# A change to a kernel

A Trainium2 kernel in Tile for eight cores. Each change is traced through the code before it is run; then its result is given, and at the end why.

## The inputs

From the reference program:

~~~python
D_MODEL = 1024
BATCH = 1
SEQ = 256
DEPTH = 2
GRID_W = 64
CTX_LEN = 256
N_EVEN = (DEPTH + 1) // 2
N_ODD = DEPTH // 2
EPS = 1e-6
ROPE_BASE = 10000.0
CHUNK = 128
Q_BLOCK = 128
RET_HEADS = 8
RET_DK = 64
RET_DV = 64
RET_WIDTH = RET_HEADS * RET_DV
SSD_HEADS = 8
SSD_HEADDIM = 64
SSD_INNER = SSD_HEADS * SSD_HEADDIM
SSD_GROUPS = 2
SSD_STATE = 128
SSD_CONV = 5
CONV_CH = SSD_INNER + 2 * SSD_GROUPS * SSD_STATE
IN0_SPLITS = [RET_WIDTH, 2 * RET_WIDTH, 3 * RET_WIDTH, 4 * RET_WIDTH, 4 * RET_WIDTH + SSD_INNER, 4 * RET_WIDTH + SSD_INNER + CONV_CH]
IN0_WIDTH = 4 * RET_WIDTH + SSD_INNER + CONV_CH + 2 * SSD_HEADS
MIX0_WIDTH = RET_WIDTH + SSD_INNER
MLA_HEADS = 16
QK_NOPE = 64
QK_ROPE = 32
V_HEAD = 64
KV_RANK = 256
Q_RANK = 768
IN1_WIDTH = Q_RANK + KV_RANK + QK_ROPE
MLA_WIDTH = MLA_HEADS * V_HEAD
_FF_CEIL = -(-8 * D_MODEL // 3)
D_FF = -(-_FF_CEIL // 256) * 256
kernel_name = 'hybrid_retention_ssd_mla_prefix_dit'
~~~

## The kernel

This version passes the check below. Parts that the changes do not touch are left out, as marked.

~~~python
import numpy as np
import ml_dtypes
import concourse.bass as bass
from concourse import mybir
from contextlib import ExitStack
ALL = ("core_a", "core_b", "hbm")
GROUPS = [list(range(8))]
A = mybir.ActivationFunctionType
O = mybir.AluOpType
X = mybir.AxisListType.X
BF = mybir.dt.bfloat16
HF = mybir.dt.float16
F32 = mybir.dt.float32
EPS = 1e-6
SM = 96.0**-0.5
LNEXP = "natural_log_exp_and_others"
SILU = "silu_and_others"
RSQRT = "abs_reciprocal_sqrt_and_small"
TAGS = {
    "wo0": "W16", "wmo": "W16", "wmi": "WMI", "oall2": "WMI",
    "wg0": "WG", "wg1": "WG", "wu0": "WU", "wu1": "WU",
    "wa1": "E1", "ag0c": "E1", "ag1": "E1",
    "wa2": "E2", "ag0l": "E2", "part1": "E2",
    "aT": "E0", "part0c": "E0", "red1": "E0",
    "labc": "L4", "red0c": "L4",
    "wa0": "A4", "part0l": "A4",
    "red0l": "diag",
    "ofin": "xo", "hid0c": "H", "hid1": "H", "rcvQ": "L4x", "mAg": "L4x", "wkp": "A4",
    "pexp0": "wB", "pexp1": "wC", "pexp2": "wqk", "pexp3": "wsel",
    "sz": "wB", "pT0": "Dm", "pT1": "e2", "pT2": "mret", "pT3": "mrx",
    "wqn": "M", "wqp": "PR", "osend": "PSx", "oall": "PRx",
    "kn": "sgz", "vv": "conv2", "qn": "raw0", "qp": "raw1",
}
def input_shard_spec():
    return {
# ... lines 36 to 38 left out
        "c_ctx": (ALL,),
        "w_ada": (None, ALL, None),
        "w_ffn_gate": (None, None, ALL),
        "w_ffn_up": (None, None, ALL),
# ... lines 43 to 50 left out
def rope_angles(rot_dim):
    t = np.arange(256)
    n = rot_dim // 4
    inv = 10000.0 ** (-np.arange(n, dtype=np.float32) / n)
    ang = np.concatenate([(t // 64)[:, None] * inv, (t % 64)[:, None] * inv], -1).astype(np.float32)
    return np.cos(ang).T, np.sin(ang).T
def f16_consts():
    t = np.arange(128)[:, None]
    i = np.arange(128)[None, :]
    masks = np.zeros((128, 128))
    masks[64:, 64:] = 1.0 / 512
    swap = (t ^ 32) == i
    return np.concatenate([np.eye(128), np.full((128, 128), 1.0 / 1024), i >= t, i <= t, masks, swap], 1).astype(np.float16)
# ... lines 64 to 78 left out
def kernel(tc, ins, outs):
# ... lines 80 to 85 left out
    with ExitStack() as es:
# ... lines 87 to 91 left out
        ET = mybir.EngineType
        es.enter_context(tc.manual_schedule(engines={ET.Activation, ET.SP, ET.Pool, ET.PE, ET.DVE}))
        def ps(shape, dt=F32, name="p"):
            return pp.tile(shape, dt, tag="ps", name=name)
        class _SB:
            def tile(self, shape, dt, name):
                return sbp.tile(shape, dt, name=name, tag=TAGS.get(name, name))
        sb = _SB()
        V, S, G = nc.vector, nc.scalar, nc.gpsimd
# ... lines 101 to 103 left out
        def gate(inst, *on):
            for o in on:
                tc.add_manual_dep(inst.ins, o.ins.name, sync_dep)
        def dma(out, in_, eng=None):
            return (eng or nc.sync).dma_start(out=out, in_=in_)
        def load(shape, dt, src, name, eng=None):
            t = sb.tile(shape, dt, name=name)
            dma(t[:], src, eng)
            return t
        class Exchanges:
            def __init__(self, outs_, n):
                self.stack = es.enter_context(ExitStack())
                self.cc = self.stack.enter_context(tc.collective(replica_groups=GROUPS, shared_outs=[o[:] for o in outs_], sems=n))
                self.free = iter(self.cc.sems)
            def send(self, out, in_, **pattern):
                sem = next(self.free)
                return sem, self.cc.remote_dma_broadcast_einops(out, in_, remote_sem=sem, **pattern), out
            def gather(self, out, in_):
                return self.send(out, in_, repeat="R p f -> S p R f")
            def scatter(self, out, in_):
                return self.send(out, in_, rearrange="R p S f -> S p R f")
            def receive(self, sent):
                for sem, inc, out in sent:
                    self.cc.wait_inc(sem, inc, acquire=[out])
            def close(self):
                self.stack.close()
        def warm(n):
            p = ps([128, 512], name="pwarm")
            for i in range(n):
                mm(p[:], ident, wrm[:], start=True, stop=True)
        xo = sb.tile([64, 1024], BF, name="xo")
# ... lines 135 to 137 left out
        cond = sb.tile([128, 2], BF, name="cond")
        dma(cond[:, 0:1], ins["c_ctx"][:].rearrange("(p o) -> p o", o=1), G)
        dma(cond[:, 1:2], ins["c"][0].rearrange("(p o) -> p o", o=1), G)
        mAg = sb.tile([128, 8, 32], F32, name="mAg")
        aT = sb.tile([128, 8, 512], HF, name="aT")
# ... lines 143 to 147 left out
        brow = sb.tile([48, 2, 128], BF, name="brow")
        dma(brow[:], ins["b_ada"][:, :].rearrange("l (t p) -> t l p", p=128), S)
        par = sb.tile([128, 8], BF, name="par")
# ... lines 151 to 158 left out
        wtm = sb.tile([128, 8, 130], BF, name="wtm")
        load_tm = lambda i: dma(wtm[:, :, 64 * i : 64 * i + 64], win[:, :, bass.ds(pid * 64 + 1024 + 512 * i, 64)])
        c_one = sb.tile([128, 1], F32, name="c_one")
        G.memset(c_one[:], 1.0)
        c_l8 = sb.tile([128, 1], F32, name="c_l8")
        G.memset(c_l8[:], float(np.log(0.125)))
        epst = sb.tile([128, 3], F32, name="epst")
# ... lines 166 to 168 left out
        epsS = sb.tile([128, 1], F32, name="epsS")
        G.memset(epsS[0:64, :], 1.0)
        G.memset(epsS[64:128, :], EPS)
        Dm = sb.tile([128, 2, 256], F32, name="Dm")
        G.iota(Dm[:], [[-128, 2], [1, 256]], 0, -1, allow_small_or_imprecise_dtypes=True)
        raw = []
        for c in range(3):
            r_ = sb.tile([128, 2, 260], HF, name=f"raw{c}")
# ... lines 177 to 179 left out
        onesF = sb.tile([128, 128], HF, name="onesF")
        G.memset(onesF[:], 1.0)
        wrm = sb.tile([128, 512], HF, name="wrm")
        G.memset(wrm[:], 0.0)
        sc = sb.tile([128, 2], F32, name="sc")
        scb = sb.tile([128, 2], HF, name="scb")
        def ada(pa, t0, w, ntile, w0=0):
            for t in range(ntile):
                mm(pa[:, t0 + t, :], w[:, 128 * (w0 + t) : 128 * (w0 + t) + 128], scb[:], start=True, stop=True)
        def rms_bcast(sq_list, T, eps, name, dt=F32):
            p = ps([128, T], name="prms")
            for i, s_ in enumerate(sq_list):
                mm(p[:], ones, s_, start=i == 0, stop=i == len(sq_list) - 1)
            r = sb.tile([128, T], dt, name=name)
            act(r[:], p[:], A.Abs_reciprocal_sqrt, bias=eps)
            return r
        ss = sb.tile([64, 2], F32, name="ss")
        sqj = sb.tile([64, 1024], BF, name="sqj")
        act(sqj[:, 0:512], xo[:, 0:512], A.Square, accum_out=ss[:, 0:1])
        V.tensor_tensor_reduce(sqj[:, 512:1024], xo[:, 512:1024], xo[:, 512:1024], 1.0 / 1024, EPS, O.mult, O.add, ss[:, 1:2])
        rt = sb.tile([64, 1], F32, name="rt")
        act(rt[:], ss[:, 0:1], A.Ln, scale=1.0 / 1024, bias=ss[:, 1:2])
        act(rt[:], rt[:], A.Exp, scale=-0.5)
        act(sc[:], cond[:], A.Exp, scale=-1.0)
        xn = sb.tile([64, 1024], HF, name="xn")
        xsnd = sb.tile([128, 8, 64], HF, name="xsnd")
# ... lines 206 to 208 left out
        for hf in range(2):
            pxs.append(ps([128, 4, 64], HF, name="pxs"))
            for d in range(4):
                nc.tensor.transpose(pxs[hf][:, d, :], xn[:, 512 * hf + 128 * d : 512 * hf + 128 * d + 128], ident[0:64, 0:64])
        V.tensor_scalar(sc[:], sc[:], 1.0, None, O.add)
        V.reciprocal(sc[:], sc[:])
        V.tensor_tensor(scb[:], sc[:], cond[:], O.mult)
        V.tensor_copy(xsnd[:, 0:4, :], pxs[0][:])
        pA = ps([128, 16, 2], name="padaA")
        ada(pA, 0, wa0, 16)
        act(xsnd[:, 4:8, :], pxs[1][:], A.Copy)
        mA = sb.tile([128, 16, 2], F32, name="mA")
        V.tensor_copy(mA[:], pA[:])
        idb = sb.tile([64, 64], BF, name="idb")
# ... lines 223 to 229 left out
        hT = sb.tile([128, 8, 64], F32, name="hT")
        hT_i = act(hT[:], pxo[:], A.Copy)
        warm(11)
        bT = sb.tile([128, 96], F32, name="bT")
        V.tensor_copy(bT[:], pbr[:])
        V.tensor_scalar(bT[:, 8:16], bT[:, 8:16], 1.0, None, O.add)
        xv = xsnd[:].rearrange("p d (s i) -> p (d s) i", s=2)
        av = [aT[:, 4 * h : 4 * h + 4, :].rearrange("p d (s r i) -> p (d s) r i", s=2, r=8) for h in range(2)]
# ... lines 238 to 244 left out
        wqk = sb.tile([128, 8, 128], BF, name="wqk")
        gate(load_tm(0), hT_i)
        load_tm(1)
        dma(wqk[:, :, 0:64], win[:, :, bass.ds(pid * 64, 64)])
        dma(wqk[:, :, 64:128], win[:, :, bass.ds(pid * 64 + 512, 64)])
        cwr = sb.tile([6, 384], BF, name="cwr")
        cwv = ins["ssd_conv_w"][0]
        cbv = ins["ssd_conv_b"][0].rearrange("(o c) -> o c", o=1)
        for rows, src in ((slice(0, 5), cwv), (slice(5, 6), cbv)):
            n = rows.stop - rows.start
            dma(cwr[rows, 0:128].rearrange("p (a c) -> p a c", a=2), src[:, bass.ds(pid * 64, 64)].unsqueeze(1).to_broadcast([n, 2, 64]))
            dma(cwr[rows, 128:384].rearrange("p (a c) -> p a c", a=2), src[:, 512:1024].rearrange("p (a c) -> p a c", a=2)[:, :, bass.ds(grp * 128, 128)])
        wB = load([128, 8, 128], BF, win[:, :, bass.ds(grp * 128 + 3072, 128)], "wB")
        cb = load([128, 640], HF, cb_d[:, 128:768], "cb")
        ones, triu, tril, maskS, swap = (cb[:, 128 * i : 128 * i + 128] for i in range(5))
        rp = load([128, 768], HF, rp_d[:], "rp")
        cosR, sinR, tabQ = (rp[:, 256 * i : 256 * i + 256] for i in range(3))
        wC = load([128, 8, 128], BF, win[:, :, bass.ds(grp * 128 + 3328, 128)], "wC")
        wxz = sb.tile([128, 8, 128], BF, name="wxz")
        dma(wxz[:, :, 0:64], win[:, :, bass.ds(pid * 64 + 2560, 64)])
        dma(wxz[:, :, 64:128], win[:, :, bass.ds(pid * 64 + 2048, 64)])
        wa1 = load([128, 4096], BF, ins["w_ada"][0][:, 2048:6144], "wa1")
        wa2 = load([128, 6144], BF, ins["w_ada"][1], "wa2")
        wnv = sb.tile([128, 8], BF, name="wnv")
        dma(wnv[0:64, :], ins["ret_gn_w"][0].rearrange("(r p) -> p r", p=64))
        dma(wnv[64:128, :], ins["ssd_norm_w"][0].rearrange("(r p) -> p r", p=64))
        wo0 = sb.tile([128, 8, 1024], BF, name="wo0")
        wov = ins["ret_ssd_w_out"][0].rearrange("(s r p) n -> s p r n", s=2, p=64)
        dma(wo0[0:64], wov[0])
        dma(wo0[64:128], wov[1])
        def load_cols(nm, l, g=None):
            w = sb.tile([128, 8, 352], BF, name=f"w{nm[0]}{l}")
            i = dma(w[:], ins[f"w_ffn_{nm}"][l].rearrange("(k p) n -> p k n", p=128))
            if g is not None:
                gate(i, g)
            return w
        def load_down(l, g=None):
            wd = sb.tile([128, 3, 1024], BF, name=f"wd{l}")
            i = dma(wd[:, 0:2, :], ins["w_ffn_down"][l][0:256, :].rearrange("(k p) n -> p k n", p=128))
            if g is not None:
                gate(i, g)
            dma(wd[0:96, 2, :], ins["w_ffn_down"][l][256:352, :])
            return wd
        parf = sb.tile([128, 8], F32, name="parf")
        V.tensor_copy(parf[:, 0:7], par[:, 0:7])
        tdt = sb.tile([128, 16, 8], F32, name="tdt")
        V.tensor_tensor(tdt[:], wdt[:].rearrange("p k (d h) -> p (k d) h", h=8), oneh[:].unsqueeze(1).to_broadcast([128, 16, 8]), O.mult)
        wdo = sb.tile([128, 8, 2], F32, name="wdo")
        V.tensor_reduce(wdo[:].rearrange("p k d -> p (k d)"), tdt[:], X, O.add)
        V.tensor_copy(wtm[:, :, 128:130], wdo[:])
        lg = sb.tile([128, 2], F32, name="lg")
        t1 = sb.tile([128, 2], F32, name="t1")
# ... lines 297 to 299 left out
        nega = sb.tile([128, 2], F32, name="nega")
        act(nega[:], parf[:, 4:6], A.Exp)
        m0a = sb.tile([128, 16, 2], F32, name="m0a")
        V.tensor_reduce(m0a[:].rearrange("p a b -> p (a b)"), mAg[:].rearrange("p r f -> p f r"), X, O.add)
        V.tensor_tensor(m0a[:], m0a[:], bT[:, 0:16].unsqueeze(2).to_broadcast([128, 16, 2]), O.add)
        for c in range(2):
            for d in range(8):
# ... lines 307 to 309 left out
                else:
                    eng = G if c == 1 and d in (3, 6) else V
                    eng.tensor_scalar(a_, a_, m0a[:, 8 + d, c : c + 1], m0a[:, d, c : c + 1], O.mult, O.add)
        V.scalar_tensor_tensor(lg[:], parf[:, 0:2], 0.0, t1[:], O.min, O.subtract)
        nlgb = sb.tile([128, 1], F32, name="nlgb")
# ... lines 315 to 317 left out
        mret = sb.tile([128, 512], F32, name="mret")
        mrx = sb.tile([128, 512], F32, name="mrx")
        e1 = sb.tile([128, 512], F32, name="e1")
        e2 = sb.tile([128, 512], F32, name="e2")
        xb = sb.tile([128, 2], F32, name="xb")
        V.tensor_scalar(xb[:], lg[:], 256.0, c_l8[:], O.mult, O.add)
        act(mrx[:], Dmf, A.Exp, scale=lg[:, 0:1], bias=xb[:, 0:1])
        act(e2[:], Dmf, A.Exp, scale=nlgb[:], bias=xb[:, 1:2])
        V.tensor_scalar(e1[:], Dmf, nlgb[:], None, O.mult)
        V.scalar_tensor_tensor(e1[:], Dmf, lg[:, 0:1], e1[:], O.mult, O.min)
        diagD = sb.tile([128, 128], HF, name="diagD")
        V.tensor_scalar(diagD[:], ident, parf[:, 6:7], None, O.mult)
        for b_ in (32, 56, 80):
            V.tensor_scalar(bT[:, b_ : b_ + 8], bT[:, b_ : b_ + 8], 1.0, None, O.add)
        act(mret[:], e1[:], A.Exp, bias=c_l8[:])
        G.tensor_tensor(mrx[:], mrx[:], e2[:], O.add)
        vg = sb.tile([128, 4, 128], HF, name="vg")
        vtm = vg[:, :, 0:64]
        pdt = sb.tile([128, 4, 2], F32, name="pdt")
# ... lines 337 to 350 left out
        cwf = sb.tile([128, 3, 6], F32, name="cwf")
        V.tensor_copy(cwf[:], pcw[:])
        dt_ = sb.tile([128, 4, 2], F32, name="dt_")
        ax = sb.tile([128, 4, 2], F32, name="ax")
# ... lines 355 to 364 left out
        qkl = sb.tile([128, 256], HF, name="qkl")
        qT = sb.tile([64, 512], HF, name="qT")
        kT = sb.tile([64, 512], HF, name="kT")
# ... lines 368 to 376 left out
        ra = sb.tile([128, 256], HF, name="ra")
        rb = sb.tile([128, 256], HF, name="rb")
        la = sb.tile([128, 4, 2], F32, name="la")
        V.tensor_tensor(la[:], dt_[:], nega[:].unsqueeze(1).to_broadcast([128, 4, 2]), O.mult)
        lah = sb.tile([128, 8], HF, name="lah")
# ... lines 382 to 386 left out
        labc = sb.tile([128, 8, 128], HF, name="labc")
        V.tensor_copy(labc[:, 0:4], lah[:, 0:4].unsqueeze(2).to_broadcast([128, 4, 128]))
        act(labc[:, 4:8], lah[:, 4:8].unsqueeze(2).to_broadcast([128, 4, 128]), A.Copy)
        ddt = sb.tile([128, 4], F32, name="ddt")
        V.tensor_tensor(ddt[:], dt_[:, :, 0], dt_[:, :, 1], O.subtract)
        diag = sb.tile([128, 3, 5, 128], HF, name="diag")
        for c in (1, 2, 0):
            G.tensor_tensor(diag[:, c], ident.unsqueeze(1).to_broadcast([128, 5, 128]), cwf[:, c, 0:5].unsqueeze(2).to_broadcast([128, 5, 128]), O.mult)
        wsel = sb.tile([128, 4, 128], HF, name="wsel")
        for t in range(4):
            G.tensor_scalar(wsel[:, t, :], triu, ddt[:, t : t + 1], dt_[:, t, 1:2], O.mult, O.add)
        def inproj_cm(w):
            pr = ps([128, 512], name="praw")
            for k in range(8):
                mm(pr[:], w[:, k, :], aT[:, k, :], start=k == 0, stop=k == 7)
            return pr
        def conv_mm(c):
            pc = ps([128, 256 if c == 0 else 512], name="pconv")
            for j in range(5):
                mm(pc[:], diag[:, c, j, :], raw[c][:, 0, j : j + 256] if c == 0 else raw[c][:, :, j : j + 256], start=j == 0, stop=j == 4)
            return pc
        def scores(kt_ap, qt_ap, t0, s):
            p = ps([128, 2, 256], name="psc")
            for a in range(2):
                mm(p[:, a, :], kt_ap[:, 128 * (t0 + a) : 128 * (t0 + a) + 128], qt_ap[:, 256 * s : 256 * s + 256], start=True, stop=True)
            return p
# ... lines 413 to 430 left out
        PR = sb.tile([128, 4, 256], HF, name="PR")
        PRx = sb.tile([128, 2, 256], HF, name="PRx")
# ... lines 433 to 435 left out
        cc_ = sb.tile([128, 4, 2], F32, name="cc_")
        V.tensor_copy(cc_[:], pcc[:])
        ncc = sb.tile([128, 4, 2], F32, name="ncc")
        V.tensor_scalar(ncc[:], pcc[:], -1.0, None, O.mult)
        tot = sb.tile([128, 2], F32, name="tot")
        V.tensor_copy(tot[:, 0:1], Rf[:, 0, 255:256])
        V.tensor_copy(tot[:, 1:2], Rb[:, 0, 0:1])
        wx = sb.tile([128, 2, 2], F32, name="wx")
# ... lines 444 to 446 left out
        M = sb.tile([128, 4, 256], HF, name="M")
        eb = sb.tile([128, 4, 128], F32, name="eb")
        def blk(R_, t, bb):
            return R_[:, t // 2, 128 * bb : 128 * bb + 128]
        def decay_bias(t):
            act(eb[:, t], blk(Rb, t, t % 2), A.Identity, bias=ncc[:, t, 1:2])
        def decay_off(t):
            o_ = 1 - t % 2
            d = 0 if o_ > t % 2 else 1
            mo = M[:, t, 128 * o_ : 128 * o_ + 128]
            act(mo, blk((Rf, Rb)[d], t, o_), A.Exp, bias=ncc[:, t, d : d + 1])
            G.tensor_scalar(mo, mo, dt_[:, t, d : d + 1], None, O.mult)
        def decay_min(t):
            V.scalar_tensor_tensor(eb[:, t], blk(Rf, t, t % 2), cc_[:, t, 0:1], eb[:, t], O.subtract, O.min)
        def decay_diag():
            act(eb[:], eb[:], A.Exp)
            for t in range(4):
                b = t % 2
                G.tensor_tensor(M[:, t, 128 * b : 128 * b + 128], eb[:, t], wsel[:, t], O.mult)
        PS = sb.tile([128, 4, 256], HF, name="PS")
        PSx = sb.tile([128, 2, 256], HF, name="PSx")
        Mx = sb.tile([128, 2, 256], HF, name="Mx")
        ex = sb.tile([128, 2, 256], HF, name="ex")
# ... lines 470 to 474 left out
        py = ps([128, 4, 64], name="pyr")
# ... lines 476 to 483 left out
        mv = sb.tile([128, 4, 2], F32, name="mv")
        st = sb.tile([128, 4, 6], F32, name="st")
# ... lines 486 to 489 left out
        grs = sb.tile([128, 4], F32, name="grs")
# ... lines 491 to 497 left out
        pr2 = inproj_cm(wC)
        act(raw[2][:, :, 2:258], pr2[:].rearrange("p (s i) -> p s i", s=2), A.Copy)
        decay_diag()
        nc.scalar.preload_act_table_set(SILU)
        BT, CT = (sb.tile([128, 512], HF, name=f"conv{c}") for c in (1, 2))
# ... lines 503 to 507 left out
        for s_ in (1, 0):
            pr = ps([128, 256], name="praw")
            for k in range(8):
                mm(pr[:], wxz[:, k, :], aT[:, k, 256 * s_ : 256 * s_ + 256], start=k == 0, stop=k == 7)
            act(raw[0][64 * s_ : 64 * s_ + 64, 0, 2:258], pr[0:64, :], A.Copy)
            prs.insert(0, pr)
        yf = sb.tile([128, 4, 64], F32, name="yf")
        for t in range(4):
            V.tensor_scalar(yf[:, t, :], py[:, t, :], mv[:, t, 0:1], grs[:, t : t + 1], O.subtract, O.mult)
        for a in range(2):
            V.tensor_scalar(Mx[:, a], ex[:, 0], wx[:, a, 0:1], None, O.mult)
            V.scalar_tensor_tensor(Mx[:, a], ex[:, 1], wx[:, a, 1:2], Mx[:, a], O.mult, O.add)
        sgz = sb.tile([128, 4, 64], HF, name="sgz")
        act(sgz[:], vg[:, :, 64:128], A.Silu)
        pS = [scores(BT, CT, *a) for a in ((0, 1), (2, 1), (0, 0))]
        pc0 = conv_mm(0)
        sz = sb.tile([128, 512], HF, name="sz")
        gate_z = lambda s_: act(sz[64:128, 256 * s_ : 256 * s_ + 256], prs[s_][64:128, :], A.Silu)
        gate_z(1)
        xsT = sb.tile([128, 256], HF, name="xsT")
        act(xsT[:], pc0[:], A.Silu, bias=cwf[:, 0, 5:6])
        gate_z(0)
        ycr = sb.tile([128, 4, 64], HF, name="ycr")
# ... lines 531 to 533 left out
        yall = [sb.tile([128, 8, 32], HF, name=f"yall{c}") for c in range(2)]
        ysend = [sb.tile([128, 8, 32], HF, name=f"ysend{c}") for c in range(2)]
        pB = ps([128, 80, 2], name="padaB")
        ada(pB, 0, wa1, 16)
        pxt = ps([128, 2, 2, 64], HF, name="pxt")
        for a in range(2):
            nc.tensor.transpose(pxt[:, a].rearrange("p s c -> p (s c)"), xsT[:, 128 * a : 128 * a + 128], ident)
        xtm = sb.tile([128, 4, 64], HF, name="xtm")
        V.tensor_copy(xtm[:].rearrange("p (s a) c -> p a s c", s=2), pxt[:])
        pyt = ps([64, 4, 128], HF, name="pyt")
        for t in range(4):
            nc.tensor.transpose(pyt[:, t, :], ycr[:, t, :], ident)
        V.tensor_tensor(PS[:, 0:2, :], pS[2][:], M[:, 0:2, :], O.mult)
        for s_ in (1, 0):
            act(ysend[s_][0:64].rearrange("p (t r) i -> p t (r i)", t=2), pyt[:, 2 * s_ : 2 * s_ + 2, :], A.Copy)
        nc.scalar.preload_act_table_set(RSQRT)
        mB = sb.tile([128, 160], F32, name="mB")
        mBg = [sb.tile([128, 8, f], F32, name=f"mBg{f}") for f in (64, 96)]
        mBs = [t[:] for t in mBg]
        ccy = es.enter_context(ExitStack())
        cc = ccy.enter_context(tc.collective(replica_groups=GROUPS, shared_outs=[mBs[0], yall[0][:], yall[1][:]], sems=3))
        def ssd_y(s_):
            p = ps([128, 256], name="pys")
            o = p[64:128, :]
            terms = [(xtm[:, a, :], PSx[:, a, :]) for a in range(2)] if s_ == 1 else []
            terms += [(xtm[:, 2 * s_ + a, :], PS[:, 2 * s_ + a, :]) for a in range(2)]
            h = slice(64 * s_, 64 * s_ + 64)
            mm(o, diagD[h, h], xsT[h, :], start=True, stop=False)
            for i, (l_, r_) in enumerate(terms):
                mm(o, l_, r_, start=False, stop=i == len(terms) - 1)
            return V.tensor_tensor(ysend[s_][64:128].rearrange("p r i -> p (r i)"), o, sz[64:128, 256 * s_ : 256 * s_ + 256], O.mult)
        ssd_y(1)
        ada(pB, 16, wa1, 16, 16)
        ys_i = ssd_y(0)
        act(mB[:, 0:64], pB[:, 0:32].rearrange("p a b -> p (a b)"), A.Copy)
        pB2 = ps([128, 48, 2], name="padaB2")
        ada(pB2, 0, wa2, 24)
        iy = {c: cc.remote_dma_broadcast_einops(yall[c][:], ysend[c][:], remote_sem=cc.sems[1 + c], rearrange="R p S f -> S p R f") for c in (1, 0)}
        i0 = cc.remote_dma_broadcast_einops(mBs[0], mB[:, 0:64], remote_sem=cc.sems[0], repeat="R p f -> S p R f")
        wg0 = load_cols("gate", 0, ys_i)
        wu0 = load_cols("up", 0)
        for c in (1, 0):
            cc.wait_inc(cc.sems[1 + c], iy[c], acquire=[yall[c][:]])
        cc.wait_inc(cc.sems[0], i0, acquire=[mBs[0]])
        ccy.close()
        ag0 = [sb.tile([128, p, 8, 256 // p], HF, name=n) for p, n in ((1, "ag0c"), (2, "ag0l"))]
        red0 = [sb.tile([128, 2048], HF, name=f"red0{n}") for n in "cl"]
        rcv = [sb.tile([128, 3, 8, 32], HF, name=f"rcv{c}") for c in range(2)]
        rcvQ = sb.tile([128, 8, 192], HF, name="rcvQ")
        oall = sb.tile([128, 8, 32], HF, name="oall")
        mall = sb.tile([128, 80, 2], F32, name="mall")
        m0 = mall[:, 0:32, :]
        m1 = mall[:, 32:80, :]
        def ada_sum(lo, hi):
            V.tensor_reduce(mall[:, lo:hi, :].rearrange("p a b -> p (a b)"), mBs[lo > 0].rearrange("p r f -> p f r"), X, O.add)
            V.tensor_tensor(mall[:, lo:hi, :], mall[:, lo:hi, :], bT[:, 16 + lo : 16 + hi].unsqueeze(2).to_broadcast([128, hi - lo, 2]), O.add)
        def bcm(m, lo, c, n=8):
            return m[:, lo : lo + n, c : c + 1].to_broadcast([128, n, 32])
        def expand(m, lo, c, name):
            t = sb.tile([128, 8, 32], HF, name=name)
            G.tensor_copy(t[:], bcm(m, lo, c))
            return t
        yn = [None, None]
        yw = [sb.tile([128, 8, 32], HF, name=f"yw{c}") for c in range(2)]
        sqy = [sb.tile([128, 8, 32], BF, name=f"sqy{c}") for c in range(2)]
        def mixer_a(c):
            V.tensor_tensor(sqy[c][:], yall[c][:], yall[c][:], O.mult)
            V.tensor_tensor(yw[c][:], yall[c][:], wnv[:].unsqueeze(2).to_broadcast([128, 8, 32]), O.mult)
        def mixer_r(c):
            pq = ps([128, 32], name="pq")
            for r in range(8):
                mm(pq[:], maskS, sqy[c][:, r, :], start=r == 0, stop=r == 7)
            rsy = sb.tile([128, 32], HF, name=f"rsy{c}")
            act(rsy[:], pq[:], A.Abs_reciprocal_sqrt, bias=epsS[:])
            return rsy
        def mixer_b(c, rsy):
            yn[c] = sb.tile([128, 8, 32], HF, name=f"yn{c}")
            V.tensor_tensor(yn[c][:], yw[c][:], rsy[:].unsqueeze(1).to_broadcast([128, 8, 32]), O.mult)
        mixer_a(1)
        mixer_a(0)
        rsy1 = mixer_r(1)
        ada(pB2, 24, wa2, 24, 24)
        act(mB[:, 64:160], pB2[:].rearrange("p a b -> p (a b)"), A.Copy)
        xch = Exchanges(ag0 + red0 + rcv + [rcvQ, oall, mBg[1]], 14)
        mixer_b(1, rsy1)
        ada_sum(0, 32)
        sh_f0 = [expand(m0, 8, c, f"sh_f0{c}") for c in (1, 0)][::-1]
        PIECES = ((0, 4), (4, 2), (6, 2))
        def proj_res(w, rhs, c, m, gate_lo, sc_lo, name, after=None):
            h = hT[:, :, 32 * c : 32 * c + 32]
            sq = sb.tile([128, 8, 32], BF, name=f"sq_{name}")
            hs = sb.tile([128, 8, 32], HF, name=f"hs_{name}")
            for hf in range(2):
                po = ps([128, 4, 32], name="po")
                for d in range(4):
                    dd = 4 * hf + d
                    for r in range(8):
                        mm(po[:, d, :], w[:, r, 128 * dd : 128 * dd + 128], rhs(r), start=r == 0, stop=r == 7)
                d4 = slice(4 * hf, 4 * hf + 4)
                extra = after() if hf == 1 and after else None
                gp = wk.tile([128, 4, 32], F32, name="gp", tag="gp")
                V.tensor_tensor(gp[:], po[:], bcm(m, gate_lo + 4 * hf, c, 4), O.mult)
                V.tensor_tensor(h[:, d4], gp[:], h[:, d4], O.add)
                i = act(sq[:, d4], h[:, d4], A.Square)
                i0 = i if hf == 0 else i0
            V.tensor_tensor(hs[:], h, bcm(m, sc_lo, c), O.mult)
            return (sq, hs), i0, extra
        def norm_a(src, c, m, sc_lo, name):
            sq = sb.tile([128, 8, 32], BF, name=f"sq_{name}")
            hs = sb.tile([128, 8, 32], HF, name=f"hs_{name}")
            for hf in range(2):
                d4 = slice(4 * hf, 4 * hf + 4)
                act(sq[:, d4], src[hf][:], A.Square)
                V.tensor_tensor(hs[:, d4], src[hf][:], bcm(m, sc_lo + 4 * hf, c, 4), O.mult)
            return sq, hs
        def norm_r(sq, name):
            return rms_bcast([sq[:, d, :] for d in range(8)], 32, c_eps, f"r_{name}", HF)
        def norm_b(sq, hs, sh, name, r=None):
            r = r or norm_r(sq, name)
            a = sb.tile([128, 8, 32], HF, name=f"a_{name}")
            for hf in range(2):
                d4 = slice(4 * hf, 4 * hf + 4)
                V.tensor_tensor(hs[:, d4], hs[:, d4], r[:].unsqueeze(1).to_broadcast([128, 4, 32]), O.mult)
            for hf in range(2):
                d4 = slice(4 * hf, 4 * hf + 4)
                i_ = V.tensor_tensor(a[:, d4], hs[:, d4], sh[:, d4], O.add)
            return a, i_
        def ffn_gather(xch, a, ag):
            pieces = ag.shape[1]
            n = 8 // pieces
            xch.receive([xch.gather(ag[:, q], a[:, n * q : n * q + n, :].rearrange("p d i -> p (d i)")) for q in range(pieces)])
            return lambda k: ag[:, k // n].rearrange("p r (d i) -> p r d i", d=n)[:, :, k % n, :]
        def pieces_of(t):
            return [t[:, 256 * lo : 256 * (lo + n)].rearrange("p (s f) -> p s f", s=8) for lo, n in PIECES]
        nn = lambda c: 128 if c < 2 else 96
        def ffn_up(weights, agk, name, split, after=None):
            wg, wu = weights[:2]
            hid = sb.tile([128, 3, 256], HF, name=name)
            hi = []
            for c in range(3):
                n = nn(c)
                pg = ps([128, 256], name="pg")
                pu = ps([128, 256], name="pu")
                for ks in (range(4), range(4, 8)) if split and c == 0 else (range(8),):
                    for p_, w_ in ((pg, wg), (pu, wu)):
                        for k in ks:
                            mm(p_[0:n, :], w_[:, k, 128 * c : 128 * c + n], agk(k), start=k == 0, stop=k == 7)
                sg = wk.tile([128, 256], F32, name="sg", tag="sg")
                act(sg[0:n, :], pg[0:n, :], A.Silu)
                i = V.tensor_tensor(hid[0:n, c, :], pu[0:n, :], sg[0:n, :], O.mult)
                hi.append(i)
                if c == 1 and after:
                    after()
            return hid, hi
        def ffn_down(weights, hid, c_, m, gate_lo, name):
            wd = weights[2]
            part = sb.tile([128, 2048], HF, name=name)
            pv = pieces_of(part)
            order = []
            for lo, n in PIECES:
                order += [(d, c) for d in range(lo, lo + n) for c in (0, 1)]
                order += [(d, 2) for d in range(lo, lo + n)]
            pds = {}
            for d, c in order:
                if c == 0:
                    pds[d] = ps([128, 256], name="pd")
                n = nn(c)
                mm(pds[d][:], wd[0:n, c, 128 * d : 128 * d + 128], hid[0:n, c, :], start=c == 0, stop=c == 2)
                if c == 2:
                    q = [i for i, (lo, _) in enumerate(PIECES) if lo <= d][-1]
                    o_ = pv[q].rearrange("p s (d i) -> p s d i", i=32)[:, :, d - PIECES[q][0], :]
                    i_ = pds[d][:].rearrange("p (s i) -> p s i", s=8)
                    g = m[:, gate_lo + d, c_ : c_ + 1]
                    if d % 2 == 0:
                        act(o_, i_, A.Copy, scale=g)
                    else:
                        last = V.tensor_scalar(o_, i_, g, None, O.mult)
            return part, last
        def ffn_scatter(xch, part, red):
            pv, rv = pieces_of(part), pieces_of(red)
            xch.receive([xch.scatter(rv[q], pv[q]) for q in range(len(PIECES))])
            return rv
        hi = sb.tile([128, 8, 64], HF, name="hi")
        lo_ = sb.tile([128, 8, 64], BF, name="lo_")
        def split(c, eng):
            c32 = slice(32 * c, 32 * c + 32)
            eng.tensor_copy(hi[:, :, c32], hT[:, :, c32])
            eng.tensor_tensor(lo_[:, :, c32], hT[:, :, c32], hi[:, :, c32], O.subtract)
        def residual(c):
            pr = [ps([128, 4, 32], name="pred") for _ in range(2)]
            for hf in range(2):
                for n, part in enumerate((hi, lo_)):
                    mm(pr[hf][:], ident, part[:, 4 * hf : 4 * hf + 4, 32 * c : 32 * c + 32], start=n == 0, stop=False)
            return pr
        def reduce_in(pr, red, qs=(0, 1, 2)):
            for q in qs:
                lo, n = PIECES[q]
                for r in range(8):
                    mm(pr[lo // 4][:, lo % 4 : lo % 4 + n, :].rearrange("p d i -> p (d i)"), ident, red[q][:, r, :], start=False, stop=lo + n in (4, 8) and r == 7)
        n_l, nl_i, rsy0 = proj_res(wo0, lambda r: yn[1][:, r, :], 1, m0, 0, 16, "f0l", lambda: mixer_r(0))
        mixer_b(0, rsy0)
        split(1, G)
        warm(2)
        a_l, _ = norm_b(*n_l, sh_f0[1], "f0l")
        ag_l = ffn_gather(xch, a_l, ag0[1])
        n_c, nc_i, _ = proj_res(wo0, lambda r: yn[0][:, r, :], 0, m0, 0, 16, "f0c")
        wd0 = load_down(0, nc_i)
        ffn0 = (wg0, wu0, wd0)
        warm(3)
        a_c, _ = norm_b(*n_c, sh_f0[0], "f0c")
        warm(3)
        ag_c = ffn_gather(xch, a_c, ag0[0])
        xch.receive([xch.gather(mBs[1], mB[:, 64:160])])
        split(0, G)
        nc.scalar.preload_act_table_set(SILU)
        hid_l, hl = ffn_up(ffn0, ag_l, "hid0l", True, lambda: ada_sum(32, 80))
        qnw = sb.tile([128, 6], BF, name="qnw")
        gate(dma(qnw[:], ins["mla_q_norm_w"][0].rearrange("(k p) -> p k", p=128)), hl[0])
        kvw = load([128, 2], BF, ins["mla_kv_norm_w"][0].rearrange("(k p) -> p k", p=128), "kvw")
        wukv = load([128, 2, 256], BF, ins["mla_w_ukv"][0].rearrange("(k p) n -> p k n", p=128), "wukv")
        wuq = load([128, 6, 192], BF, ins["mla_w_uq"][0].rearrange("(k p) n -> p k n", p=128), "wuq")
        wmi = sb.tile([128, 8, 1056], BF, name="wmi")
        wmiv = ins["mla_w_in"][0].rearrange("(k p) n -> p k n", p=128)
        dma(wmi[:, 0:3], wmiv[:, 0:3])
        part_l, pl_i = ffn_down(ffn0, hid_l, 1, m0, 24, "part0l")
        nc.scalar.preload_act_table_set(LNEXP)
        red_l = ffn_scatter(xch, part_l, red0[1])
        sh_mla = [expand(m1, 0, c, f"sh_mla{c}") for c in range(2)]
        sh_f1 = expand(m1, 24, 1, "sh_f1")
        qnf = sb.tile([128, 6], F32, name="qnf")
        G.tensor_scalar(qnf[:], qnw[:], 0.75 ** 0.5, None, O.mult)
        kvf = sb.tile([128, 2], F32, name="kvf")
        G.tensor_scalar(kvf[:], kvw[:], 0.5, None, O.mult)
        wk4 = wukv[:].rearrange("p k (h s c) -> p k s h c", h=2, s=2)
        wkn = sb.tile([128, 2, 2, 128], HF, name="wkn")
        for s in range(2):
            G.tensor_tensor(wkn[:, :, s, :].rearrange("p k (h c) -> p k h c", h=2), wk4[:, :, s], kvf[:].unsqueeze(2).unsqueeze(3).to_broadcast([128, 2, 2, 64]), O.mult)
        wuq4 = wuq[:].rearrange("p k (h c) -> p k h c", h=2)
        qb = qnf[:].unsqueeze(2).unsqueeze(3)
        wqn = sb.tile([128, 6, 2, 64], HF, name="wqn")
        G.tensor_tensor(wqn[:], wuq4[:, :, :, 0:64], qb.to_broadcast([128, 6, 2, 64]), O.mult)
        wqp = sb.tile([128, 6, 2, 2, 32], HF, name="wqp")
# ... lines 776 to 778 left out
        hid_c = sb.tile([128, 3, 256], HF, name="hid0c")
        def up_mm(w, c):
            p = ps([128, 256], name="pgu")
            for k in range(8):
                mm(p[0 : nn(c), :], w[:, k, 128 * c : 128 * c + nn(c)], ag_c(k), start=k == 0, stop=k == 7)
            return p
        def sigmoid(c, pg):
            sg = wk.tile([128, 256], F32, name="sg", tag="sg")
            s_ = sg[0 : nn(c), :]
            act(s_, pg[0 : nn(c), :], A.Exp, scale=-1.0)
            act(s_, s_, A.Ln, bias=c_one[0 : nn(c)])
            act(s_, s_, A.Exp, scale=-1.0)
            return s_
        def swiglu(c, pg, pu, s_):
            V.tensor_tensor(s_, pg[0 : nn(c), :], s_, O.mult)
            return V.tensor_tensor(hid_c[0 : nn(c), c, :], pu[0 : nn(c), :], s_, O.mult)
        hc = []
        for c in range(2):
            pg, pu = up_mm(ffn0[0], c), up_mm(ffn0[1], c)
            hc.append(swiglu(c, pg, pu, sigmoid(c, pg)))
        gate(dma(wmi[:, 3:8], wmiv[:, 3:8]), pl_i)
        fnw = load([128, 8], BF, ins["final_norm_w"][:].rearrange("(k p) -> p k", p=128), "fnw")
        ro = sb.tile([128, 2, 32], F32, name="ro")
        dma(ro[:].rearrange("p a i -> p (a i)"), ro_d[bass.ds(pid, 1)].rearrange("o p f -> (o p) f"))
        wmo = sb.tile([128, 8, 1024], BF, name="wmo")
        wmov = ins["mla_w_out"][0].rearrange("(k p) n -> p k n", p=128)
        dma(wmo[:, 0:5], wmov[:, 0:5])
        pg = up_mm(ffn0[0], 2)
        s_2 = sigmoid(2, pg)
        pr_l = residual(1)
        reduce_in(pr_l, red_l)
        sq_l, hs_l = norm_a(pr_l, 1, m1, 8, "mlal")
        for hf in range(2):
            act(hT[:, 4 * hf : 4 * hf + 4, 32:64], pr_l[hf][:], A.Copy)
        nc.scalar.preload_act_table_set(RSQRT)
        pu = up_mm(ffn0[1], 2)
        swiglu(2, pg, pu, s_2)
        wkp = sb.tile([128, 8, 2, 4, 32], BF, name="wkp")
        pe_ = lambda lo, n: wmi[:, :, lo : lo + n].unsqueeze(2).to_broadcast([128, 8, 4, n])
        G.tensor_copy(wkp[:, :, 0], pe_(1024, 32))
        G.tensor_copy(wkp[:, :, 1, :, 0:16], pe_(1040, 16))
        G.tensor_copy(wkp[:, :, 1, :, 16:32], pe_(1024, 16))
        r_l = norm_r(sq_l, "mlal")
        a_ml = sb.tile([128, 8, 32], HF, name="a_mlal")
        G.tensor_tensor(hs_l[:], hs_l[:], r_l[:].unsqueeze(1).to_broadcast([128, 8, 32]), O.mult)
        G.tensor_tensor(a_ml[:], hs_l[:], sh_mla[1][:], O.add)
        part_c, pc_i = ffn_down(ffn0, hid_c, 0, m0, 24, "part0c")
        red_c = ffn_scatter(xch, part_c, red0[0])
        def mla_cols(p, t0, a):
            for t in range(p.shape[1]):
                for k in range(8):
                    mm(p[:, t, :], wmi[:, k, 128 * (t0 + t) : 128 * (t0 + t) + 128], a[:, k, :], start=k == 0, stop=k == 7)
        def mla_kv(a):
            p = ps([128, 2, 32], name="pckv")
            mla_cols(p, 6, a)
            return p
        def mla_pe(a, n):
            p = ps([128, 2, 32], name="pkpe")
            for j in range(n):
                for k in range(8):
                    mm(p[:, j, :], wkp[:, k, j].rearrange("p a b -> p (a b)"), a[:, k, :], start=k == 0, stop=k == 7)
            return p
        def latent_sq(ps_, name):
            sq = sb.tile([128, 6, 32], BF, name=f"sqm{name}")
            t = 0
            for p in ps_:
                act(sq[:, t : t + p.shape[1]], p[:], A.Square)
                t += p.shape[1]
            return [sq[:, i, :] for i in range(t)]
        def latent_ms(sqs):
            pk = ps([128, 32], name="pmr")
            for i, sq in enumerate(sqs):
                mm(pk[:], ones, sq, start=i == 0, stop=i == len(sqs) - 1)
            return pk
        def latent_r(pk, eps, name):
            rr = sb.tile([128, 32], F32, name=f"rrm{name}")
            act(rr[:], pk[:], A.Abs_reciprocal_sqrt, bias=eps)
            return rr
        def latent_scale(out, p, rr):
            n = p.shape[1]
            return V.tensor_tensor(out.rearrange("p (c i) -> p c i", c=n), p[:], rr[:].unsqueeze(1).to_broadcast([128, n, 32]), O.mult)
        qn = sb.tile([128, 256], HF, name="qn")
        qp = sb.tile([128, 256], HF, name="qp")
        kn = sb.tile([128, 512], HF, name="kn")
        vv = sb.tile([128, 4, 128], HF, name="vv")
        snds = [sb.tile([128, 96], HF, name=f"snd{c}") for c in range(2)]
        sndq = sb.tile([128, 192], HF, name="sndq")
# ... lines 866 to 878 left out
        pe_l = mla_pe(a_ml, 2)
        sq_c, hs_c = norm_a(pr_c, 0, m1, 8, "mlac")
        a_mc, _ = norm_b(sq_c, hs_c, sh_mla[0], "mlac")
        rr_l = latent_r(pkl, c_eps4, "l")
        latent_scale(snds[1][:, 0:64], p_l, rr_l)
        kr = sb.tile([128, 2, 32], F32, name="kr")
        V.tensor_tensor(kr[:], pe_l[:], ro[:], O.mult)
        sl_i = V.tensor_tensor(snds[1][:, 64:96], kr[:, 0, :], kr[:, 1, :], O.add)
        xch.receive([xch.gather(rcvQ[:], sndq[:]), xch.send(rcv[1][:], snds[1][:].rearrange("p (c i) -> p c i", c=3), repeat="R p c i -> S p c R i")])
        p_c = mla_kv(a_mc)
        pe_c = mla_pe(a_mc, 1)
        sqc = latent_sq([p_c], "c")
        rq4 = rcvQ[:].rearrange("p r (c i) -> p r c i", c=6)
        pqp = ps([128, 256], name="pqp")
        for k in range(2):
# ... lines 894 to 897 left out
        def keys(c):
            pkn = ps([128, 256], name="pkn")
            for k in range(2):
                mm(pkn[:], wkn[:, k, 0, :], rcv[c][:, k, :, :].rearrange('p r i -> p (r i)'), start=k == 0, stop=k == 1)
            act(kn[:, 256 * c : 256 * c + 256], pkn[:], A.Copy)
        def values(c):
            pv = ps([128, 2, 128], name="pv")
            for t in range(2):
                for k in range(2):
                    mm(pv[:, t, :], rcv[c][:, k, 4 * t : 4 * t + 4, :].rearrange('p r i -> p (r i)'), wkn[:, k, 1, :], start=k == 0, stop=k == 1)
            return pv
        V.tensor_copy(snds[0][:, 64:96], pe_c[:, 0, :])
        sc_i = latent_scale(snds[0][:, 0:64], p_c, rr_c)
        xch.receive([xch.send(rcv[0][:], snds[0][:].rearrange("p (c i) -> p c i", c=3), repeat="R p c i -> S p c R i")])
        gate(dma(wmo[:, 5:8], wmov[:, 5:8]), sc_i)
        wg1 = load_cols("gate", 1)
        wu1 = load_cols("up", 1)
        for k in range(2, 6):
            mm(pqp[:], wqp[:, k].rearrange("p h s c -> p (h s c)"), rq4[:, :, k, :], start=False, stop=k == 5)
        pqn = ps([128, 256], name="pqn")
        for k in range(6):
            mm(pqn[:], wqn[:, k].rearrange("p h c -> p (h c)"), rq4[:, :, k, :], start=k == 0, stop=k == 5)
        V.tensor_tensor(qp[:], pqp[:], tabQ, O.mult)
        V.tensor_scalar(qn[:], pqn[:], -SM, None, O.mult)
        keys(1)
        pvs = [None, values(1)]
        osend = sb.tile([128, 8, 32], HF, name="osend")
        mnl = sb.tile([128, 4], F32, name="mnl")
        mn = sb.tile([128, 4], F32, name="mn")
        se = sb.tile([128, 4], F32, name="se")
        units = [(qt, h) for qt in range(2) for h in range(2)]
        pscs = []
        def score_pe(u, c):
            qt, h = units[u]
            hs_ = slice(64 * h, 64 * h + 64)
            mm(pscs[u][:, 256 * c : 256 * c + 256], qp[hs_, 128 * qt : 128 * qt + 128], rcv[c][hs_, 2].rearrange("p r i -> p (r i)"), start=True, stop=False)
        def score_nope(u, c):
            qt, h = units[u]
            hs_ = slice(64 * h, 64 * h + 64)
            mm(pscs[u][:, 256 * c : 256 * c + 256], qn[hs_, 128 * qt : 128 * qt + 128], kn[hs_, 256 * c : 256 * c + 256], start=False, stop=True)
        for u in range(4):
            pscs.append(ps([128, 512], name="patt"))
            score_pe(u, 1)
        for u in range(4):
            score_nope(u, 1)
        low = lambda u: V.tensor_reduce(mnl[:, u : u + 1], pscs[u][:, 256:512], X, O.min)
        for u in range(3):
            low(u)
# ... lines 946 to 951 left out
        pvs[0] = values(0)
        act(vv[:, 2:4, :], pvs[1][:], A.Copy)
        pes = []
        for u in range(4):
            pe = sb.tile([128, 512], HF, name=f"pexp{u}")
            V.tensor_tensor_reduce(pe[:, 0:256], pscs[u][:, 0:256], wrm[:, 0:256], 1.0, mnl[:, u : u + 1], O.add, O.min, mn[:, u : u + 1])
            act(pe[:], pscs[u][:], A.Exp, scale=-1.0, bias=mn[:, u : u + 1], accum_out=se[:, u : u + 1])
            if u == 0:
# ... lines 960 to 962 left out
        on = sb.tile([128, 2, 128], HF, name="on")
# ... lines 964 to 969 left out
        def flip(u):
            ptr = ptrs[u]
            for kt in range(4):
                nc.tensor.transpose(ptr[:, kt, :], pes[u][:, 128 * kt : 128 * kt + 128], ident)
            pT = sb.tile([128, 4, 128], HF, name=f"pT{u}")
            V.tensor_copy(pT[:], ptr[:])
            pTs.append(pT)
        def weigh(u):
            qt, h = units[u]
            for kt in range(4):
                mm(pos[qt][:, h, :], pTs[u][:, kt, :], vv[:, kt, 64 * h : 64 * h + 64], start=kt == 0, stop=kt == 3)
        def divide(qt):
            V.tensor_tensor(on[:, qt].rearrange("p (h c) -> p h c", h=2), pos[qt][:], se[:, 2 * qt : 2 * qt + 2].unsqueeze(2).to_broadcast([128, 2, 64]), O.mult)
        def close(qt):
            pon = pons[qt]
            nc.tensor.transpose(pon[:], on[:, qt], ident)
            return act(osend[:, 4 * qt : 4 * qt + 4, :], pon[:].rearrange("p (s i) -> p s i", s=4), A.Copy)
        flip(0)
        flip(1)
# ... lines 989 to 992 left out
        flip(3)
        weigh(2)
        divide(0)
        weigh(3)
        close(0)
        divide(1)
        os_i = close(1)
        nc.scalar.preload_act_table_set(RSQRT)
        wd1 = load_down(1, os_i)
        xch.receive([xch.scatter(oall[:], osend[:])])
        xch.close()
        ag1 = sb.tile([128, 2, 8, 128], HF, name="ag1")
        red1 = sb.tile([128, 2048], HF, name="red1")
        oall2 = sb.tile([32, 8192], BF, name="oall2")
        xch = Exchanges([ag1, red1, oall2], 8)
        n_1, _, _ = proj_res(wmo, lambda r: oall[:, r, :], 1, m1, 16, 32, "f1")
        split(1, G)
        warm(2)
        a_1, a1_i = norm_b(*n_1, sh_f1, "f1")
        ag_1 = ffn_gather(xch, a_1, ag1)
        gate(nc.scalar.preload_act_table_set(SILU), a1_i)
        warm(7)
        hid_1, _ = ffn_up((wg1, wu1), ag_1, "hid1", True)
        ffn1 = (wg1, wu1, wd1)
        part_1, _ = ffn_down(ffn1, hid_1, 1, m1, 40, "part1")
        nc.scalar.preload_act_table_set(RSQRT)
        red_1 = ffn_scatter(xch, part_1, red1)
        pr_1 = residual(1)
        reduce_in(pr_1, red_1)
        sqf = sb.tile([128, 8, 32], BF, name="sqf")
        hw = sb.tile([128, 8, 32], HF, name="hw")
# ... lines 1024 to 1030 left out
        rf = sb.tile([32, 1], F32, name="rf")
        act(rf[:], prf[:], A.Abs_reciprocal_sqrt, bias=c_eps[0:32])
        ofin = sb.tile([32, 1024], BF, name="ofin")
# ... lines 1034 to 1036 left out
        V.tensor_scalar(ofin[:, 0:256], pfs[0][:, 0:256], rf[:], None, O.mult)
        act(ofin[:, 512:768], pfs[1][:, 0:256], A.Copy, scale=rf[:])
        V.tensor_scalar(ofin[:, 256:512], pfs[0][:, 256:512], rf[:], None, O.mult)
        V.tensor_scalar(ofin[:, 768:1024], pfs[1][:, 256:512], rf[:], None, O.mult)
        OUT = [(lo, n, oall2[:, 8 * lo : 8 * (lo + n)].rearrange("p (r f) -> p r f", r=8)) for lo, n in ((0, 256), (256, 384), (640, 384))]
        xch.receive([xch.gather(o, ofin[:, lo : lo + n]) for lo, n, o in OUT])
        xch.close()
        for lo, n, o in OUT:
            nc.sync.dma_start(out=outs[0][0].rearrange("(r p) n -> p r n", p=32)[:, :, lo : lo + n], in_=o)
~~~

## The check

Each version is built for the chip and then run in the instruction-level simulator with its race detector on. The run must end, and the outputs must be finite and agree with the reference within bounds. A version can fail by a data race, a semaphore race, a deadlock, NaN or inf, wrong values, a read of memory that it has not written, or a refusal by the build. The simulator fills memory that was never written with NaN and refuses most reads of bytes that still belong to an earlier tile. Tile gives a tile its slot at its first write; tiles of one tag take their slots in the order in which the code first writes them, while other ready work may be reordered; a deadlock over slots is found when the kernel is built. The race detector takes semaphore waits and drains, with what follows from them, as order. Queue order serves between TensorE's matmuls and transposes, except in the row-tile case below; on another engine it does not order a compute instruction's write after an earlier compute instruction's read, whatever the distance. It also counts as data races, when nothing orders them, two engines on one PSUM bank and 32-partition quadrant, reads included; two matmuls from different row tiles of one tiling mode into one bank and quadrant; and two Pool instructions in which different Q7 cores both read or both write the same 16 partitions, the cores being counted from each operand's start partition. A wait on an engine's compute instruction covers its earlier compute instructions. Most reads of SBUF or PSUM bytes last written under another tensor's name are refused, padding included.

## Change 1, to the kernel above

~~~diff
--- before.py
+++ after.py
@@ -19,7 +19,7 @@
 TAGS = {
     "wo0": "W16", "wmo": "W16", "wmi": "WMI", "oall2": "WMI",
     "wg0": "WG", "wg1": "WG", "wu0": "WU", "wu1": "WU",
-    "wa1": "E1", "ag0c": "E1", "ag1": "E1",
+    "wa1": "E1", "wa2b": "E1", "ag0c": "E1", "ag1": "E1",
     "wa2": "E2", "ag0l": "E2", "part1": "E2",
     "aT": "E0", "part0c": "E0", "red1": "E0",
     "labc": "L4", "red0c": "L4",
@@ -264,7 +264,7 @@
         dma(wxz[:, :, 0:64], win[:, :, bass.ds(pid * 64 + 2560, 64)])
         dma(wxz[:, :, 64:128], win[:, :, bass.ds(pid * 64 + 2048, 64)])
         wa1 = load([128, 4096], BF, ins["w_ada"][0][:, 2048:6144], "wa1")
-        wa2 = load([128, 6144], BF, ins["w_ada"][1], "wa2")
+        wa2 = load([128, 3072], BF, ins["w_ada"][1][:, 0:3072], "wa2")
         wnv = sb.tile([128, 8], BF, name="wnv")
         dma(wnv[0:64, :], ins["ret_gn_w"][0].rearrange("(r p) -> p r", p=64))
         dma(wnv[64:128, :], ins["ssd_norm_w"][0].rearrange("(r p) -> p r", p=64))
@@ -548,7 +548,7 @@
             act(ysend[s_][0:64].rearrange("p (t r) i -> p t (r i)", t=2), pyt[:, 2 * s_ : 2 * s_ + 2, :], A.Copy)
         nc.scalar.preload_act_table_set(RSQRT)
         mB = sb.tile([128, 160], F32, name="mB")
-        mBg = [sb.tile([128, 8, f], F32, name=f"mBg{f}") for f in (64, 96)]
+        mBg = [sb.tile([128, 8, f], F32, name=f"mBg{i}") for i, f in enumerate((64, 48, 48))]
         mBs = [t[:] for t in mBg]
         ccy = es.enter_context(ExitStack())
         cc = ccy.enter_context(tc.collective(replica_groups=GROUPS, shared_outs=[mBs[0], yall[0][:], yall[1][:]], sems=3))
@@ -566,7 +566,7 @@
         ada(pB, 16, wa1, 16, 16)
         ys_i = ssd_y(0)
         act(mB[:, 0:64], pB[:, 0:32].rearrange("p a b -> p (a b)"), A.Copy)
-        pB2 = ps([128, 48, 2], name="padaB2")
+        pB2 = ps([128, 24, 2], name="padaB2")
         ada(pB2, 0, wa2, 24)
         iy = {c: cc.remote_dma_broadcast_einops(yall[c][:], ysend[c][:], remote_sem=cc.sems[1 + c], rearrange="R p S f -> S p R f") for c in (1, 0)}
         i0 = cc.remote_dma_broadcast_einops(mBs[0], mB[:, 0:64], remote_sem=cc.sems[0], repeat="R p f -> S p R f")
@@ -585,7 +585,7 @@
         m0 = mall[:, 0:32, :]
         m1 = mall[:, 32:80, :]
         def ada_sum(lo, hi):
-            V.tensor_reduce(mall[:, lo:hi, :].rearrange("p a b -> p (a b)"), mBs[lo > 0].rearrange("p r f -> p f r"), X, O.add)
+            V.tensor_reduce(mall[:, lo:hi, :].rearrange("p a b -> p (a b)"), mBs[(0, 32, 56).index(lo)].rearrange("p r f -> p f r"), X, O.add)
             V.tensor_tensor(mall[:, lo:hi, :], mall[:, lo:hi, :], bT[:, 16 + lo : 16 + hi].unsqueeze(2).to_broadcast([128, hi - lo, 2]), O.add)
         def bcm(m, lo, c, n=8):
             return m[:, lo : lo + n, c : c + 1].to_broadcast([128, n, 32])
@@ -612,9 +612,8 @@
         mixer_a(1)
         mixer_a(0)
         rsy1 = mixer_r(1)
-        ada(pB2, 24, wa2, 24, 24)
-        act(mB[:, 64:160], pB2[:].rearrange("p a b -> p (a b)"), A.Copy)
-        xch = Exchanges(ag0 + red0 + rcv + [rcvQ, oall, mBg[1]], 14)
+        act(mB[:, 64:112], pB2[:].rearrange("p a b -> p (a b)"), A.Copy)
+        xch = Exchanges(ag0 + red0 + rcv + [rcvQ, oall, mBg[1], mBg[2]], 15)
         mixer_b(1, rsy1)
         ada_sum(0, 32)
         sh_f0 = [expand(m0, 8, c, f"sh_f0{c}") for c in (1, 0)][::-1]
@@ -743,10 +742,10 @@
         a_c, _ = norm_b(*n_c, sh_f0[0], "f0c")
         warm(3)
         ag_c = ffn_gather(xch, a_c, ag0[0])
-        xch.receive([xch.gather(mBs[1], mB[:, 64:160])])
+        xch.receive([xch.gather(mBs[1], mB[:, 64:112])])
         split(0, G)
         nc.scalar.preload_act_table_set(SILU)
-        hid_l, hl = ffn_up(ffn0, ag_l, "hid0l", True, lambda: ada_sum(32, 80))
+        hid_l, hl = ffn_up(ffn0, ag_l, "hid0l", True, lambda: ada_sum(32, 56))
         qnw = sb.tile([128, 6], BF, name="qnw")
         gate(dma(qnw[:], ins["mla_q_norm_w"][0].rearrange("(k p) -> p k", p=128)), hl[0])
         kvw = load([128, 2], BF, ins["mla_kv_norm_w"][0].rearrange("(k p) -> p k", p=128), "kvw")
@@ -759,7 +758,6 @@
         nc.scalar.preload_act_table_set(LNEXP)
         red_l = ffn_scatter(xch, part_l, red0[1])
         sh_mla = [expand(m1, 0, c, f"sh_mla{c}") for c in range(2)]
-        sh_f1 = expand(m1, 24, 1, "sh_f1")
         qnf = sb.tile([128, 6], F32, name="qnf")
         G.tensor_scalar(qnf[:], qnw[:], 0.75 ** 0.5, None, O.mult)
         kvf = sb.tile([128, 2], F32, name="kvf")
@@ -824,6 +822,8 @@
         G.tensor_tensor(a_ml[:], hs_l[:], sh_mla[1][:], O.add)
         part_c, pc_i = ffn_down(ffn0, hid_c, 0, m0, 24, "part0c")
         red_c = ffn_scatter(xch, part_c, red0[0])
+        wa2b = sb.tile([128, 3072], BF, name="wa2b")
+        gate(dma(wa2b[:], ins["w_ada"][1][:, 3072:6144]), pc_i)
         def mla_cols(p, t0, a):
             for t in range(p.shape[1]):
                 for k in range(8):
@@ -906,9 +906,13 @@
                 for k in range(2):
                     mm(pv[:, t, :], rcv[c][:, k, 4 * t : 4 * t + 4, :].rearrange('p r i -> p (r i)'), wkn[:, k, 1, :], start=k == 0, stop=k == 1)
             return pv
+        pB3 = ps([128, 24, 2], name="padaB3")
+        ada(pB3, 0, wa2b, 24)
+        mB_i = V.tensor_copy(mB[:, 112:160], pB3[:].rearrange("p a b -> p (a b)"))
         V.tensor_copy(snds[0][:, 64:96], pe_c[:, 0, :])
         sc_i = latent_scale(snds[0][:, 0:64], p_c, rr_c)
         xch.receive([xch.send(rcv[0][:], snds[0][:].rearrange("p (c i) -> p c i", c=3), repeat="R p c i -> S p c R i")])
+        mB3 = xch.gather(mBs[2], mB[:, 112:160])
         gate(dma(wmo[:, 5:8], wmov[:, 5:8]), sc_i)
         wg1 = load_cols("gate", 1)
         wu1 = load_cols("up", 1)
@@ -999,12 +1003,14 @@
         os_i = close(1)
         nc.scalar.preload_act_table_set(RSQRT)
         wd1 = load_down(1, os_i)
-        xch.receive([xch.scatter(oall[:], osend[:])])
+        xch.receive([mB3, xch.scatter(oall[:], osend[:])])
+        ada_sum(56, 80)
         xch.close()
         ag1 = sb.tile([128, 2, 8, 128], HF, name="ag1")
         red1 = sb.tile([128, 2048], HF, name="red1")
         oall2 = sb.tile([32, 8192], BF, name="oall2")
         xch = Exchanges([ag1, red1, oall2], 8)
+        sh_f1 = expand(m1, 24, 1, "sh_f1")
         n_1, _, _ = proj_res(wmo, lambda r: oall[:, r, :], 1, m1, 16, 32, "f1")
         split(1, G)
         warm(2)
~~~

### Trace

1. The hunks, in order.
 - TAGS: `wa2b` joins tag E1 (with `wa1`, `ag0c`, `ag1`).
 - `wa2` shrinks to [128, 3072], loaded from columns 0:3072 (tag E2).
 - `mBg` becomes three F32 tiles with f = 64, 48, 48, named `mBg0` to `mBg2`.
 - `pB2` becomes [128, 24, 2].
 - `ada_sum` picks its buffer with `(0, 32, 56).index(lo)`.
 - The second `ada` on `pB2` goes, `mB[:, 64:112]` is written, and `Exchanges` gets `mBg[2]` and 15 semaphores.
 - The second gather sends 64:112, and the callback is `ada_sum(32, 56)`.
 - `sh_f1` leaves its old place.
 - `wa2b` is loaded after the c scatter, gated on `pc_i`.
 - `pB3` is computed, copied to `mB[:, 112:160]` and sent as `mB3`.
 - `mB3` is received beside `oall`, then `ada_sum(56, 80)` runs.
 - `sh_f1` is expanded after the second `Exchanges`.

2. Shapes of the split matrix. `ada(pB2, 0, wa2, 24)` reads columns 128·t to 128·t+128: t = 0 gives 0:128, t = 12 gives 1536:1664, t = 23 gives 2944:3072, the last column loaded. `ada(pB3, 0, wa2b, 24)` reads the same ranges of the other half, so output tile t there is old tile 24+t. Each output is [128, 2]; 24 of them fill 48 F32 columns, which matches 64:112 and 112:160 of the 160-wide `mB`. Both halves fit.

3. Modulation indices. `m1` is `mall[:, 32:80]`. The first half sums 32:56, that is `m1` 0:24; the second sums 56:80, that is `m1` 24:48. Readers before `ada_sum(56, 80)`: `expand(m1, 0, ...)` reads 0:8, and `norm_a(..., m1, 8, ...)` reads 8:16. Does anything printed read `m1` 24 or above early? The old `sh_f1 = expand(m1, 24, 1, "sh_f1")` did, and it was moved. `proj_res(wmo, ..., m1, 16, 32, "f1")` reads 16:24 and 32:40, and the last `ffn_down` reads 40:48; both stand after the new sum. The bias slice is `bT[:, 72:96]`, the end of the 96 columns, and the +1.0 on 80:88 (`m1` 32:40) was done long before. No reader runs ahead of its writer.

4. The index lookup. `ada_sum(0, 32)` gives `mBs[0]` (64 = 32·2), `ada_sum(32, 56)` gives `mBs[1]` (48 = 24·2), `ada_sum(56, 80)` gives `mBs[2]` (48). Each reduce over r has matching input and output widths. All operands are F32 in SBUF.

5. Semaphores of `xch`. The sends in order: `ag_l` 2 (indices 0, 1), `ag_c` 1 (2), `mBs[1]` 1 (3), `red_l` 3 (4 to 6), `red_c` 3 (7 to 9), `rcvQ` 10, `rcv[1]` 11, `rcv[0]` 12, `mB3` 13, `oall` 14. That is 15 of 15, each semaphore used by one send. `mB3` is a tuple (sem, inc, out), the form `receive` iterates over, and its wait stands before `xch.close()`. Can another increment meet that wait? Its semaphore is index 13 alone, so no.

6. Sources of the sends. `mB[:, 112:160]` is written by `V.tensor_copy(mB[:, 112:160], pB3[:]...)` before `xch.gather(mBs[2], mB[:, 112:160])`. The earlier gather reads 64:112, disjoint bytes. The write-then-send dependence is on a tracked tile, so the transfer waits for the copy. Nothing later writes `mB`.

7. Slot E1. First writes in code order: `wa1`, then `ag0c` when `Exchanges` opens or receives, then `wa2b`, then `ag1`. The order in the dictionary is not the order of use. `wa2b` takes 6144 bytes per partition against 8192 of `wa1`, so the slot does not grow, and E2 shrinks from 12288 to 6144.

8. Does `wa2b` overwrite `ag0c` while it is needed? Its readers are `up_mm(..., c)` for c = 0, 1, 2 through `ag_c(k)`. The last is `pu = up_mm(ffn0[1], 2)`, which feeds `swiglu(2, ...)`, `hid_c`, and then `ffn_down(ffn0, hid_c, ...)`, whose `last` is `pc_i`. The DMA is gated on `pc_i`, so those matmuls have completed through data dependences. Could a peer's late write land in the bytes? `xch.receive([xch.gather(ag[:, q], ...)])` waits for the full increment before the first reader; the Trainium skill's DMA page says that only the full count means all the data landed. Each peer sends `ag0c` once. The overwrite is ordered.

9. Does this reuse form a cycle? `ag0c` is a shared output of `xch`, still open when `wa2b` is written, and `xch.close()` needs `mB3`, which needs `wa2b`. If closing were itself an access to `ag0c`, the slot would wait for a close that waits for the slot. The printed `close` only calls `self.stack.close()`; the printed accesses to the output are the opening, the `wait_inc(..., acquire=[out])` and the matmul reads, all earlier. No printed line shows an access at close. What the collective's exit does is not printed, so a residual doubt remains, but no cycle can be drawn from the lines.

10. Queue order. The new DMA on `nc.sync` waits for `pc_i`, which depends on PE, Activation and Vector work written before it. What follows it on that queue (`wmo[:, 5:8]`, `wg1`, `wu1`) is needed later. PE reaches `ada(pB3...)` after the first two `pqp` steps and stalls only for the 3072-column load, which depends on nothing after it.

11. PSUM. `pB3` takes one more tile of tag `ps`. Printed live tiles there are `pqp`, `p_c`, `pe_c` and perhaps the key mean-square tile, whose lines are partly left out. `pB3` is freed by the Vector copy at once, before the four `patt` tiles. It holds its own bank, so the open `pqp` group (`start` at k = 0, continued at k = 2 to 5) keeps its bits: the PSUM page of the Trainium skill limits a `first_mm` clear to the bank of its output. Each `pB3` column pair is a single start-and-stop matmul, so clearing the bank's bits for the next pair harms nothing. The Vector copy follows the matmuls by dependence, and no other engine reads that bank.

12. Neighbours on the engines. On Pool, `expand` of `sh_f1` precedes `split(1, G)`; it writes its own tile with all partitions starting at 0, so each core stays on its own partitions. On Vector, `ada_sum(56, 80)` reduces and then adds in place, a tracked dependence. `norm_b(*n_1, sh_f1, ...)` reads `sh_f1` later. `scb` has its own tag and remains valid for the late `ada`.

13. Weighing. The riskiest new access is the `wa2b` load into the bytes of `ag0c` while the exchange is open. It is closed by the receive before `up_mm` and by `gate(..., pc_i)`. The remaining worry is a slot cycle through the close of the exchange, which no printed line supports. The forecast is that the version passes.

Verdict before the run: it passes the check (chance of passing: 72 in 100).

### Result

The version passed the check.

## Why change 1 passed

A near version deadlocked:

~~~text
concourse.bass_interp.DeadlockException: Deadlock detected!
Tile mBg48_670 (needed by I-766, InstRemoteDMABroadcastHostgenTriggerAnt from kernel.py::116) is waiting for a slot of tag 'mBg48' (without tag= or offset=, a tile's tag is its name) of pool 'sb' (bufs=1); all of that tag's slots are held by mBg48_669.
If the tiles on a line above must be live at the same time, raise bufs= for their tag or give some of them another tag.
Core 0, ins I-767, InstRegisterAlu from kernel.py::116 deadlocked waiting for instruction I-766, InstRemoteDMABroadcastHostgenTriggerAnt from kernel.py::116 to start in instruction I-767
[cut]
~~~

From that version to this one:

~~~diff
--- before.py
+++ after.py
@@ -549,5 +549,5 @@
         nc.scalar.preload_act_table_set(RSQRT)
         mB = sb.tile([128, 160], F32, name="mB")
-        mBg = [sb.tile([128, 8, f], F32, name=f"mBg{f}") for f in (64, 48, 48)]
+        mBg = [sb.tile([128, 8, f], F32, name=f"mBg{i}") for i, f in enumerate((64, 48, 48))]
         mBs = [t[:] for t in mBg]
         ccy = es.enter_context(ExitStack())
~~~

The easiest place to break was the slot of the two half-width receive buffers. `sb.tile` passes `tag=TAGS.get(name, name)`, and no `mBg` name is in `TAGS`, so a tile's name is its tag. The message gives pool 'sb' bufs=1.

The near version named tiles by width, `f"mBg{f}"` over `(64, 48, 48)`, so two of them shared tag 'mBg48'. Both are outputs of one `Exchanges`, listed as `mBg[1], mBg[2]`. The message shows `mBg48_670`, needed by I-766, waiting for the slot held by `mBg48_669`. Counted with the left-out markers, kernel.py::116 is the `self.cc = ...tc.collective(...)` line, so I-766 belongs to the opening of the exchange, which needs a slot for each output; `mBg48_669` is still to be read by `ada_sum(32, 56)`, so likely it cannot be released by then.

The passing line, `name=f"mBg{i}") for i, f in enumerate((64, 48, 48))`, gives tags mBg0, mBg1 and mBg2, one slot each. The rule comes from the code and the message.

The other risk is `wa2b` taking the E1 slot of `ag0c` inside the open exchange. `wa2b` is not an output of that exchange (`ag0c` is), and its load is gated on `pc_i`, which follows the last `up_mm` read of `ag0c` through `hid_c`.

On a chip. No chip run of this version is shown, and a pass in the simulator leaves that open.

The trace in hindsight. The forecast was right, but the trace missed the near failure: step 1 recorded "named `mBg0` to `mBg2`", and no step asked which slots those names get. Step 9 is false where it lists "the opening, the `wait_inc(..., acquire=[out])` and the matmul reads" as the printed accesses: the send `xch.gather(ag[:, q], ...)` also writes `ag0c`; it too is earlier, so the conclusion stands. Step 8 is false where it says that `xch.receive(...)` waits, and step 13 leans on it: `wait_inc` here only declares the coming count and holds no engine, and it is this core's later accesses to the buffer in `acquire=`, such as the `up_mm` reads of `ag0c`, that wait for the full count; the order claimed still holds. Steps 8 and 9, on E1, carried the forecast. Step 11 leaned on left-out lines for the live PSUM tiles. The pass settles the cycle doubt of step 9 for this build.

To carry over. When a receive buffer is split into several tiles that one open exchange lists as outputs, check that each tile's name maps to its own tag, since here the tag defaults to the name and the pool has one slot per tag.
